# A change to a kernel

A Trainium2 kernel in Tile for eight cores. Each change is traced through the code before it is run; then its result is given, and at the end why.

## The inputs

From the reference program:

~~~python
D_MODEL = 1024
BATCH = 1
SEQ = 512
DEPTH = 1
N_MEM = 256
EPS = 1e-6
MLSTM_HEADS = 4
MLSTM_HEAD_DIM = D_MODEL // MLSTM_HEADS
MLSTM_DIM = MLSTM_HEADS * MLSTM_HEAD_DIM
MLSTM_CHUNK = 128
CONV_WIDTH = 4
SGU_GROUPS = 8
SGU_GROUP_DIM = D_MODEL // SGU_GROUPS
SGU_DIM = SGU_GROUPS * SGU_GROUP_DIM
SGU_CHUNK = 128
N_BRANCH = 2
IN_WIDTHS = (2 * MLSTM_DIM, MLSTM_DIM, MLSTM_DIM, MLSTM_HEADS, MLSTM_HEADS, SGU_DIM, SGU_DIM, N_BRANCH * D_MODEL)
IN_DIM = sum(IN_WIDTHS)
SPLIT_POINTS = tuple(int(s) for s in np.cumsum(IN_WIDTHS)[:-1])
XATTN_HEADS = 4
XATTN_HEAD_DIM = D_MODEL // XATTN_HEADS
XATTN_DIM = XATTN_HEADS * XATTN_HEAD_DIM
MOE_GROUPS = 4
EXPERTS_PER_GROUP = 8
N_EXPERTS = MOE_GROUPS * EXPERTS_PER_GROUP
MOE_TOPK = 2
EXPERT_FF = D_MODEL // 2
MOE_BLOCK = 128
kernel_name = 'hybrid_mlstm_sgu_xattn_hmoe'
~~~

The reference program's inputs, by name, type and shape, before any split over the cores:

~~~text
x: bfloat16 [1, 512, 1024]
mem: bfloat16 [1, 256, 1024]
norm_mix_g: bfloat16 [1, 1024]
w_in: bfloat16 [1, 1024, 8200]
b_gate: bfloat16 [1, 2048]
b_if: bfloat16 [1, 8]
conv_w: bfloat16 [1, 4, 2048]
conv_b: bfloat16 [1, 2048]
mh_norm_g: bfloat16 [1, 1024]
sgu_norm_g: bfloat16 [1, 1024]
w_s: bfloat16 [1, 8, 128, 128]
b_s: bfloat16 [1, 8, 128]
w_out: bfloat16 [1, 1024, 1024]
norm_x_g: bfloat16 [1, 1024]
norm_mem_g: bfloat16 [1, 1024]
w_xq: bfloat16 [1, 1024, 1024]
w_xkv: bfloat16 [1, 1024, 2048]
w_xo: bfloat16 [1, 1024, 1024]
norm_moe_g: bfloat16 [1, 1024]
w_rg: bfloat16 [1, 1024, 4]
b_rg: bfloat16 [1, 4]
w_re: bfloat16 [1, 1024, 32]
b_re: bfloat16 [1, 32]
w1: bfloat16 [1, 32, 1024, 512]
w3: bfloat16 [1, 32, 1024, 512]
w2: bfloat16 [1, 32, 512, 1024]
norm_f_g: bfloat16 [1024]
~~~

## The kernel

This version passes the check below. Parts that the changes do not touch are left out, as marked.

~~~python
import concourse.bass as bass
from concourse import mybir
f32 = mybir.dt.float32
f32r = mybir.dt.float32r
bf16 = mybir.dt.bfloat16
f16 = mybir.dt.float16
AF = mybir.ActivationFunctionType
ALU = mybir.AluOpType
AX = mybir.AxisListType
EPS = 1e-6
P8 = ("core_a", "core_b", "hbm")
GROUPS = [list(range(8))]
CAP = 64
def input_shard_spec():
    return {
        "w_s": (None, P8, None, None),
        "b_s": (None, P8, None),
        "mh_norm_g": (None, P8),
        "sgu_norm_g": (None, P8),
    }
def kernel(tc, ins, outs):
    nc = tc.nc
    V, S, T, G, D = nc.vector, nc.scalar, nc.tensor, nc.gpsimd, nc.sync
# ... lines 24 to 32 left out
    with es:
        cp = es.enter_context(tc.tile_pool(name="cp", bufs=1))
        wp = es.enter_context(tc.tile_pool(name="wp", bufs=13))
        sp = es.enter_context(tc.tile_pool(name="sp", bufs=1))
        tp = es.enter_context(tc.tile_pool(name="tp", bufs=8))
        pm = es.enter_context(tc.tile_pool(name="pm", bufs=4, space=bass.MemoryType.PSUM))
        pt = es.enter_context(tc.tile_pool(name="pt", bufs=2, space=bass.MemoryType.PSUM))
        psm = es.enter_context(tc.tile_pool(name="psm", bufs=2, space=bass.MemoryType.PSUM))
        def W8(shape, dt, name):
            return wp.tile(shape, dt, name=name, tag="W8")
        def W4(shape, dt, name):
            return wp.tile(shape, dt, name=name, tag="W4", bufs=5)
        def W2(shape, dt, name):
            return wp.tile(shape, dt, name=name, tag="W2", bufs=8)
        def t512(dt=f32, name="t512", shape=None):
            return tp.tile(shape or [128, 512], dt, name=name, tag="t512")
        def mm512(name="mm", shape=None):
            return pm.tile(shape or [128, 512], f32, name=name, tag="mm")
        def trp(shape, dt, name="tr"):
            return pt.tile(shape, dt, name=name, tag="tr")
        def smp(shape, name="smp"):
            return psm.tile(shape, f32, name=name, tag="sm")
        from concourse.masks import make_identity
        id32 = cp.tile([128, 128], f32, name="id32")
        make_identity(nc, id32[:])
        id16 = cp.tile([128, 128], bf16, name="id16")
        make_identity(nc, id16[:])
        id16h = cp.tile([128, 128], f16, name="id16h")
        V.tensor_copy(id16h[:], id32[:])
        ones32 = cp.tile([128, 128], f32, name="ones32")
        V.memset(ones32[:], 1.0)
        mhalf = cp.tile([128, 4], f32, name="mhalf")
        V.memset(mhalf[:], -0.5)
        tri32 = cp.tile([128, 128], f32, name="tri32")
        G.affine_select(tri32[:], ones32[:], pattern=[[1, 128]], compare_op=ALU.is_ge, fill=0.0, base=0, channel_multiplier=-1)
        pair32 = cp.tile([128, 128], f32, name="pair32")
# ... lines 69 to 71 left out
        tri64 = cp.tile([128, 128], bf16, name="tri64")
        V.tensor_copy(tri64[:], tri32[:])
        V.memset(tri64[0:64, 64:128], 0.0)
        one64 = cp.tile([128, 128], bf16, name="one64")
# ... lines 76 to 78 left out
        iot = cp.tile([128, 256], bf16, name="iot")
        G.iota(iot[:], pattern=[[1, 256]], base=1, channel_multiplier=0, allow_small_or_imprecise_dtypes=True)
        off = cp.tile([128, 4], f32, name="off")
        G.iota(off[:], pattern=[[CAP, 4]], base=0, channel_multiplier=0, allow_small_or_imprecise_dtypes=True)
        vE = cp.tile([128, 4, 129], f32, name="vE")
# ... lines 84 to 86 left out
        rows = cp.tile([48, 128], bf16, name="rows")
        cw = ins["conv_w"][0]
        wt = wp.tile([128, 8, 264], bf16, name="wt", tag="W4", bufs=5)
        wqk = W8([128, 8, 512], bf16, "wqk")
        memt = wp.tile([128, 2, 1024], bf16, name="memt", tag="W4", bufs=5)
        wkv = wp.tile([128, 2, 8, 128], bf16, name="wkv", tag="W4", bufs=5)
# ... lines 93 to 104 left out
        bif = cp.tile([128, 8], bf16, name="bif")
# ... lines 106 to 118 left out
        bsB = cp.tile([128, 128], bf16, name="bsB")
        D.dma_start(bsB[:], ins["b_s"][0, 0].partition_broadcast(128))
        ws = cp.tile([128, 128], bf16, name="ws")
        D.dma_start(ws[:], ins["w_s"][0, 0])
        xres = cp.tile([128, 512], bf16, name="xres")
        gx = cp.tile([128, 512], bf16, name="gx")
        gm = cp.tile([128, 512], bf16, name="gm")
        gf = cp.tile([128, 512], bf16, name="gf")
        for hf in range(2):
# ... lines 128 to 133 left out
        wr = cp.tile([128, 8, 36], bf16, name="wr")
        D.dma_start(wr[:, :, 0:4], ins["w_rg"][0].rearrange("(k p) c -> p k c", p=128))
        D.dma_start(wr[:, :, 4:36], ins["w_re"][0].rearrange("(k p) c -> p k c", p=128))
        br = cp.tile([128, 36], bf16, name="br")
        D.dma_start(br[:, 0:4], ins["b_rg"][0].partition_broadcast(128))
        D.dma_start(br[:, 4:36], ins["b_re"][0].partition_broadcast(128))
        def load_big(name):
            r = []
            src = ins[name][0].rearrange("(k p) c -> p k c", p=128)
            for q in range(2):
                t = W8([128, 4, 1024], bf16, f"{name}_{q}")
                D.dma_start(t[:], src[:, q * 4:q * 4 + 4, :])
                r.append(t)
            return lambda k: r[k // 4][:, k % 4, :]
        wrm = cp.tile([128, 512], bf16, name="wrm")
        V.memset(wrm[:], 0.0)
        def warm(n):
            ps = smp([128, 512], "warm")
            for _ in range(n):
                T.matmul(ps[:], lhsT=wrm[:, 0:128], rhs=wrm[:], start=True, stop=True)
        def rsqrt_mean(dst, ss, n, tmp):
            w = ss.shape[-1]
            V.tensor_scalar(tmp, ss, 1.0 / n, EPS, op0=ALU.mult, op1=ALU.add)
            G.tensor_tensor(dst, tmp, mhalf[:, 0:w], op=ALU.pow)
        def sumsq(acc, src, on_act, shape):
            junk = tp.tile(shape, bf16, name="junk", tag="junk", bufs=1)
            if on_act:
                S.activation(junk[:], src, AF.Square, accum_out=acc)
            else:
                V.scalar_tensor_tensor(junk[:], src, 1.0, src, op0=ALU.mult, op1=ALU.mult, accum_out=acc)
        def gain_T(src, n, cl, gcol, hi, lo, name):
            W = n * 128
            for k in range(8):
                ps = trp([128, 512], bf16, name + "T") if k % 2 else psm.tile([128, 512], bf16, name=name + "T", tag="sm")
                for j in range(n):
                    T.transpose(ps[:, j * 128:(j + 1) * 128], src[:, j, k * 128:(k + 1) * 128], id16[:])
                gc = cl[:, gcol + k:gcol + k + 1]
                S.activation(hi[:, k, :], ps[:, 0:W], AF.Copy, scale=gc)
                V.scalar_tensor_tensor(lo[:, k, :], ps[:, 0:W], gc, hi[:, k, :], op0=ALU.mult, op1=ALU.subtract)
        man = tc.manual_schedule(engines={mybir.EngineType.DVE, mybir.EngineType.Activation})
        with man:
            cols = cp.tile([128, 40], f32, name="cols")
# ... lines 176 to 181 left out
            cols2 = cp.tile([128, 40], f32, name="cols2")
            ssx = cp.tile([128, 4], f32, name="ssx")
            tmx = cp.tile([128, 4], f32, name="tmx")
            rsx = cp.tile([128, 4], f32, name="rsx")
# ... lines 186 to 188 left out
        def bcast_rows(dst, rs, n, name):
            ps = smp([128, n * 128], name + "p")
            for j in range(n):
                dg = tp.tile([128, 128], f32, name="diag", tag="diag", bufs=2)
                V.tensor_scalar(dg[:], id32[:], rs[:, j:j + 1], None, op0=ALU.mult)
                T.matmul(ps[:, j * 128:(j + 1) * 128], lhsT=ones32[:], rhs=dg[:], start=True, stop=True)
            S.copy(dst, ps[:])
        psA = [mm512(f"psA{j}") for j in range(4)]
        for c0, c1 in ((0, 128), (128, 264)):
# ... lines 198 to 202 left out
        rB = cp.tile([128, 512], f32, name="rB")
# ... lines 204 to 207 left out
        hb = cp.tile([128, 4], f32, name="hb")
# ... lines 209 to 211 left out
        gsv = cp.tile([128, 4, 128], f32, name="gsv")
        ssv = cp.tile([128, 4], f32, name="ssv")
        ifr = cp.tile([128, 4, 8], f32, name="ifr")
# ... lines 215 to 218 left out
        for j in range(4):
            sumsq(ssv[:, j:j + 1], gsv[:, j, :], False, [128, 128])
        def allgather(dst, src, pat="R p f -> S p R f"):
            with tc.collective(replica_groups=GROUPS, shared_outs=[dst], sems=1) as cc:
                (recv,) = cc.sems
                inc = cc.remote_dma_broadcast_einops(dst, src, remote_sem=recv, repeat=pat)
                cc.wait_inc(recv, inc, acquire=[dst])
        AG = dict(repeat="R p f -> S p R f")
        A2A = dict(rearrange="R p S f -> S p R f")
        def exchange(xs):
            with tc.collective(replica_groups=GROUPS, shared_outs=[x_[0] for x_ in xs], sems=len(xs)) as cc:
                sems = list(cc.sems)
                incs = [cc.remote_dma_broadcast_einops(d, s_, remote_sem=r, **kw) for (d, s_, kw), r in zip(xs, sems)]
                for (d, s_, kw), r, inc in zip(xs, sems, incs):
                    cc.wait_inc(r, inc, acquire=[d])
        def alltoall(dst, src, pat="R p S f -> S p R f"):
            with tc.collective(replica_groups=GROUPS, shared_outs=[dst], sems=1) as cc:
                (recv,) = cc.sems
                inc = cc.remote_dma_broadcast_einops(dst, src, remote_sem=recv, rearrange=pat)
                cc.wait_inc(recv, inc, acquire=[dst])
        ssvA = cp.tile([128, 8, 4], f32, name="ssvA")
        allgather(ssvA[:], ssv[:])
        ig = cp.tile([128, 4], f32, name="ig")
        fg = cp.tile([128, 4], f32, name="fg")
        V.tensor_copy(ig[:], ifr[:, :, bass.ds(hsel, 1)].rearrange("p j o -> p (j o)"))
        V.tensor_copy(fg[:], ifr[:, :, bass.ds(hsel + 4, 1)].rearrange("p j o -> p (j o)"))
        lf = cp.tile([128, 4], f32, name="lf")
        t0 = cp.tile([128, 4], f32, name="t0")
# ... lines 247 to 250 left out
        lfc = cp.tile([128, 4], f32, name="lfc")
# ... lines 252 to 255 left out
        def qk(c):
# ... lines 257 to 259 left out
            raw = tp.tile([128, 515], f32, name="raw", tag="raw", bufs=2)
# ... lines 261 to 270 left out
        gate_t = {}
        def proj(i):
            ps = mm512(f"psg{i}")
            for k in range(8):
# ... lines 275 to 291 left out
        Fc = cp.tile([128, 4], f32, name="Fc")
        V.tensor_copy(Fc[:], psF[:])
        ac = cp.tile([128, 4], f32, name="ac")
# ... lines 295 to 299 left out
        zrow = tp.tile([1, 512], f32, name="zrow", tag="raw", bufs=2)
        V.memset(zrow[:], 0.0)
        Mrow = tp.tile([1, 512], f32, name="Mrow", tag="raw", bufs=2)
        V.tensor_tensor_scan(Mrow[:], psr[0:1, :], zrow[:], 0.0, op0=ALU.max, op1=ALU.max)
        go = proj(1)
        ssm = cp.tile([128, 2], f32, name="ssm")
        rsm = cp.tile([128, 2], f32, name="rsm")
        tmm = cp.tile([128, 2], f32, name="tmm")
# ... lines 308 to 310 left out
        rBm = cp.tile([128, 256], f32, name="rBm")
# ... lines 312 to 315 left out
        MB = t512(f32, "MB")
# ... lines 317 to 320 left out
        enm = cp.tile([128, 4], f32, name="enm")
        V.tensor_tensor(enm[:], psm4[:], Fc[:], op=ALU.add)
        S.activation(enm[:], enm[:], AF.Exp, scale=-1.0)
        PT = []
        for j in range(4):
            W = 512 - 128 * j
            E = t512(f32, "E")
# ... lines 328 to 337 left out
        ssh = cp.tile([128, 4], f32, name="ssh")
        for i in range(4):
# ... lines 340 to 342 left out
            den = tp.tile([128, 1], f32, name="den", tag="den", bufs=4)
# ... lines 344 to 348 left out
        sshA = cp.tile([128, 8, 4], f32, name="sshA")
# ... lines 350 to 353 left out
        wsT = cp.tile([128, 128], f32, name="wsT")
        wsm = cp.tile([128, 128], bf16, name="wsm")
# ... lines 356 to 359 left out
        ssv2 = cp.tile([128, 4], f32, name="ssv2")
        V.tensor_reduce(ssv2[:], ssvA[:].rearrange("p r j -> p j r"), axis=AX.X, op=ALU.add)
        rsv = cp.tile([128, 4], f32, name="rsv")
        tmv = cp.tile([128, 4], f32, name="tmv")
        rsqrt_mean(rsv[:], ssv2[:], 1024, tmv[:])
        psmix = mm512("psmix")
        for j in range(4):
            vn = tp.tile([128, 128], f32, name="vn", tag="diag", bufs=2)
            V.tensor_scalar(vn[:], gsv[:, j, :], rsv[:, j:j + 1], None, op0=ALU.mult)
            T.matmul(psmix[:, j * 128:(j + 1) * 128], lhsT=vn[:], rhs=wsT[:], start=True, stop=True)
        bsh = cp.tile([128, 128], f32, name="bsh")
# ... lines 371 to 379 left out
        ssh2 = cp.tile([128, 4], f32, name="ssh2")
        V.tensor_tensor(ssh2[:].unsqueeze(1), sshA[:, bass.ds(hsel * 2, 1), :], sshA[:, bass.ds(hsel * 2 + 1, 1), :], op=ALU.add)
        rsh = cp.tile([128, 4], f32, name="rsh")
        tmh = cp.tile([128, 4], f32, name="tmh")
# ... lines 384 to 404 left out
        yrcv = cp.tile([128, 8, 2, 64], bf16, name="yrcv")
# ... lines 406 to 420 left out
        w1t, w3t, w2t = [], [], []
        def load_expert(e, after):
            for lst, nm, w, af in zip((w1t, w3t, w2t), ("w1", "w3", "w2"), (512, 512, 1024), after):
                t = W8([128, 4096 // w, w], bf16, f"{nm}_{e}")
                if af is not None:
                    G.tensor_copy(t[0:1, 0, 0:1], af)
                D.dma_start(t[:], ins[nm][0, bass.ds(pid + 8 * e, 1)].rearrange("o (k p) c -> p (o k) c", p=128))
                lst.append(t)
        load_expert(0, [None] * 3)
        load_expert(1, [yrcv[0:1, 0, 0, 0:1]] * 3)
        load_expert(2, [yrcv[0:1, 0, 0, 0:1]] * 3)
        def gemm_res(name, ident, res):
            ps = mm512(name)
            T.matmul(ps[:], lhsT=ident, rhs=res, start=True, stop=True)
            return ps
        def gemm_half(lhs, w, ps):
            for k in range(8):
                for l in range(2):
                    for hf in range(2):
                        T.matmul(ps[hf * 64:(hf + 1) * 64, :], lhsT=lhs[:, k, l, :], rhs=w(k)[:, hf * 512:(hf + 1) * 512],
                                 start=False, stop=True, skip_group_check=True)
            return ps
        def rms_pair(s1, name):
            pp = smp([128, 1], name + "p")
            T.matmul(pp[:], lhsT=pair32[:], rhs=s1[:], start=True, stop=True)
            r = cp.tile([128, 1], f32, name=name + "r")
            rsqrt_mean(r[:], pp[:], 1024, s1[:])
            return r
        def hilo_T(ps_in, gain, name, s1):
            o = W2([128, 2, 4, 2, 64], bf16, name)
            xs = []
            for q in range(2):
                xg = t512(f32, f"{name}g{q}", [128, 256])
                V.tensor_tensor(xg[:], ps_in[:, q * 256:(q + 1) * 256], gain[:, q * 256:(q + 1) * 256], op=ALU.mult)
                xs.append(xg)
            sumsq(s1[:], ps_in[:], True, [128, 512])
            for q in range(2):
                ps = trp([128, 512], f32, name + "T")
                for c in range(2):
                    T.transpose(ps[:, c * 128:(c + 1) * 128], xs[q][:, c * 128:(c + 1) * 128], id32[:])
                pv = ps[:, 0:256].rearrange("p (c h t) -> p h c t", c=2, h=2)
                S.copy(o[:, :, 2 * q:2 * q + 2, 0, :], pv)
                V.tensor_tensor(o[:, :, 2 * q:2 * q + 2, 1, :], pv, o[:, :, 2 * q:2 * q + 2, 0, :], op=ALU.subtract)
            return o[:].rearrange("p h c l t -> p (h c) l t"), xs
        pso = gemm_half(yrcv, wo, gemm_res("pso", id16[:], xres[:]))
        x1 = cp.tile([128, 512], f32, name="x1")
        with tc.manual_schedule(engines={mybir.EngineType.DVE, mybir.EngineType.Activation}):
            s1 = cp.tile([128, 1], f32, name="r1s")
            xqT, _ = hilo_T(pso, gx, "xqT", s1)
            r1 = rms_pair(s1, "r1")
            S.copy(x1[:], pso[:])
        nr1 = cp.tile([128, 2], f32, name="nr1")
        V.tensor_scalar(nr1[:, 0:1], r1[:], 1.0 / 16.0, None, op0=ALU.mult)
        V.tensor_scalar(nr1[:, 1:2], r1[:], -1.0 / 16.0, None, op0=ALU.mult)
        qx = [W2([128, 4, 64], f32, f"qx{g}") for g in range(2)]
        for g in range(2):
            psq = mm512(f"psq{g}", [128, 4, 128])
            for c in range(4):
                for k in range(8):
                    T.matmul(psq[:, c, :], lhsT=wxq(k)[:, (4 * g + c) * 128:(4 * g + c + 1) * 128], rhs=xqT[:, k].rearrange("p l t -> p (l t)"), start=(k == 0), stop=(k == 7))
            S.copy(qx[g][:], psq[:, :, 64:128])
            V.tensor_tensor(qx[g][:], psq[:, :, 0:64], qx[g][:], op=ALU.add)
        prT = []
        psx = gemm_res("psx", id32[:], x1[:])
        for hp in range(2):
            pss = mm512("pss")
            for dt_ in range(2):
                for hh in range(2):
                    R = 2 * (2 * hp + hh) + dt_
                    T.matmul(pss[hh * 64:(hh + 1) * 64, 0:256], lhsT=qx[hp][:, R % 4, :], rhs=kr[:, R, :], start=(dt_ == 0), stop=(dt_ == 1))
            mx = cp.tile([128, 2], f32, name=f"mx{hp}")
            V.tensor_reduce(mx[:, 0:1], pss[:, 0:256], axis=AX.X, op=ALU.max)
            V.tensor_tensor(mx[:, 1:2], mx[:, 0:1], nr1[:, 1:2], op=ALU.mult)
            pe = W2([128, 256], f32, f"pe{hp}")
            pr = cp.tile([128, 256], f16, name=f"pr{hp}")
            sm = cp.tile([128, 1], f32, name=f"sm{hp}")
            S.activation(pe[:], pss[:, 0:256], AF.Exp, scale=nr1[:, 0:1], bias=mx[:, 1:2], accum_out=sm[:])
            V.reciprocal(sm[:], sm[:])
            V.tensor_scalar(pr[:], pe[:], sm[:], None, op0=ALU.mult)
            psp = trp([128, 512], f16, "psp")
            for b in range(2):
                T.transpose(psp[:, b * 128:(b + 1) * 128], pr[:, b * 128:(b + 1) * 128], id16h[:])
            pT = cp.tile([128, 256], f16, name=f"prT{hp}")
            V.tensor_copy(pT[:], psp[:, 0:256])
            prT.append(pT)
        ao = W2([128, 8, 2, 64], bf16, "ao")
        for hp in range(2):
            psa = mm512("psa", [128, 4, 128])
            for r in range(4):
                R = 4 * hp + r
                hh = r // 2
                vv = vr[:, R, :].bitcast(f16).rearrange("p (l m c) -> p l m c", l=2, m=2)
                for mt in range(2):
                    for l in range(2):
                        T.matmul(psa[:, r, 0:64], lhsT=vv[:, l, mt, :], rhs=prT[hp][:, mt * 128 + hh * 64:mt * 128 + hh * 64 + 64],
                                 start=(mt == 0 and l == 0), stop=(mt == 1 and l == 1))
            hs = slice(4 * hp, 4 * hp + 4)
            S.copy(ao[:, hs, 0, :], psa[:, :, 0:64])
            V.tensor_tensor(ao[:, hs, 1, :], psa[:, :, 0:64], ao[:, hs, 0, :], op=ALU.subtract)
        psx = gemm_half(ao, wxo, psx)
        x2 = cp.tile([128, 512], f32, name="x2")
        with tc.manual_schedule(engines={mybir.EngineType.DVE, mybir.EngineType.Activation}):
            s2 = cp.tile([128, 1], f32, name="r2s")
            xmT, xms = hilo_T(psx, gm, "xmT", s2)
            r2 = rms_pair(s2, "r2")
            xsend = W2([128, 256], f32, "xsend")
            for q in range(2):
                S.activation(xsend[:, q * 128:(q + 1) * 128].bitcast(bf16), xms[q][:], AF.Copy, scale=r2[:])
            S.copy(x2[:], psx[:])
        xrcv = [W4([128, 8, 128], f32, f"xrcv{q}") for q in range(2)]
        psl = smp([128, 36], "psl")
        for k in range(8):
            for l in range(2):
                for hf in range(2):
                    T.matmul(psl[hf * 64:(hf + 1) * 64, :], lhsT=xmT[:, k, l, :], rhs=wr[:, k, :], start=(k == 0 and l == 0), stop=(k == 7 and l == 1))
        lg = cp.tile([128, 36], f32, name="lg")
        V.scalar_tensor_tensor(lg[:], psl[:], r2[:], br[:], op0=ALU.mult, op1=ALU.add)
        gmx = cp.tile([128, 1], f32, name="gmx")
        ngm = cp.tile([128, 1], f32, name="ngm")
        V.tensor_reduce(gmx[:], lg[:, 0:4], axis=AX.X, op=ALU.max)
        V.tensor_scalar(ngm[:], gmx[:], -1.0, None, op0=ALU.mult)
        gex = cp.tile([128, 4], f32, name="gex")
        gsm = cp.tile([128, 1], f32, name="gsm")
        S.activation(gex[:], lg[:, 0:4], AF.Exp, bias=ngm[:], accum_out=gsm[:])
        gad = cp.tile([128, 4], f32, name="gad")
        V.tensor_scalar(gad[:], lg[:, 0:4], gmx[:], -1e30, op0=ALU.is_lt, op1=ALU.mult)
        em = cp.tile([128, 32], f32, name="em")
        V.tensor_tensor(em[:].rearrange("p (g e) -> p g e", g=4), lg[:, 4:36].rearrange("p (g e) -> p g e", g=4), gad[:].unsqueeze(2).to_broadcast([128, 4, 8]), op=ALU.add)
        top = cp.tile([128, 8], f32, name="top")
        V.max(top[:], em[:])
        mk = cp.tile([128, 32], f32, name="mk")
        V.tensor_scalar(mk[:], em[:], top[:, 1:2], None, op0=ALU.is_ge)
        mrcv = cp.tile([128, 8, 32], f32, name="mrcv")
        dv = cp.tile([128, 1], f32, name="dv")
        V.tensor_tensor(dv[:], top[:, 1:2], top[:, 0:1], op=ALU.subtract)
        ev = cp.tile([128, 1], f32, name="ev")
        S.activation(ev[:], dv[:], AF.Exp)
        den = cp.tile([128, 1], f32, name="deng")
        V.scalar_tensor_tensor(den[:], ev[:], 1.0, gsm[:], op0=ALU.add, op1=ALU.mult)
        w1g = cp.tile([128, 2], f32, name="w1g")
        V.reciprocal(w1g[:, 0:1], den[:])
        V.tensor_tensor(w1g[:, 1:2], w1g[:, 0:1], ev[:], op=ALU.mult)
        gt = cp.tile([128, 32], f32, name="gt")
        gb_ = cp.tile([128, 32], f32, name="gb_")
        V.tensor_scalar(gb_[:], em[:], top[:, 1:2], w1g[:, 1:2], op0=ALU.is_equal, op1=ALU.mult)
        V.tensor_scalar(gt[:], em[:], top[:, 0:1], w1g[:, 0:1], op0=ALU.is_equal, op1=ALU.mult)
        V.tensor_tensor(gt[:], gt[:], gb_[:], op=ALU.add)
        grcv = cp.tile([128, 8, 32], f32, name="grcv")
        exchange([(xrcv[0][:], xsend[:, 0:128], AG), (mrcv[:], mk[:], AG), (xrcv[1][:], xsend[:, 128:256], AG), (grcv[:], gt[:], AG)])
        load_expert(3, [grcv[0:1, 0, 0:1]] * 3)
        xall = [t[:].bitcast(bf16) for t in xrcv]
        msk = cp.tile([128, 8, 4], bf16, name="msk")
        V.tensor_copy(msk[:].unsqueeze(3), mrcv[:].rearrange("p r (i c) -> p r i c", c=8)[:, :, :, bass.ds(pid, 1)])
        psP = smp([128, 8, 4], "psP")
        T.matmul(psP[:], lhsT=tri64[:], rhs=msk[:], start=True, stop=True)
        for R in range(7):
            T.matmul(psP[:, R + 1:8, :], lhsT=one64[:], rhs=msk[:, R:R + 1, :].to_broadcast([128, 7 - R, 4]), start=False, stop=True, skip_group_check=True)
        ok = cp.tile([128, 8, 4], f32, name="ok")
        posS = cp.tile([128, 8, 4], f32, name="posS")
        V.scalar_tensor_tensor(ok[:], psP[:], CAP + 0.5, msk[:], op0=ALU.is_lt, op1=ALU.mult)
        sl4 = cp.tile([128, 8, 4], f32, name="sl4")
        V.tensor_tensor(sl4[:], psP[:], off[:].unsqueeze(1).to_broadcast([128, 8, 4]), op=ALU.add)
        V.tensor_tensor(sl4[:], sl4[:], ok[:], op=ALU.mult)
        sl = cp.tile([128, 8], f32, name="sl")
        V.tensor_reduce(sl[:], sl4[:], axis=AX.X, op=ALU.add)
        oh = W4([128, 8, 256], bf16, "oh")
        og = W4([64, 8, 256], bf16, "og")
        for R in range(8):
            V.tensor_scalar(oh[:, R, :], iot[:], sl[:, R:R + 1], None, op0=ALU.is_equal)
        Gs = cp.tile([128, 8, 4], f32, name="Gs")
        V.tensor_copy(Gs[:].unsqueeze(3), grcv[:].rearrange("p r (i c) -> p r i c", c=8)[:, :, :, bass.ds(pid, 1)])
        gsel = cp.tile([128, 8], f32, name="gsel")
        V.tensor_reduce(gsel[:], Gs[:], axis=AX.X, op=ALU.add)
        for R in range(8):
            G.tensor_scalar(og[:, R, :], iot[0:64, :], sl[0:64, R:R + 1], gsel[0:64, R:R + 1], op0=ALU.is_equal, op1=ALU.mult)
        xgT = W4([128, 8, 256], bf16, "xgT")
        for c in range(4):
            pp = [mm512(f"psg{h}") for h in range(2)]
            for R in range(8):
                for h in range(2):
                    hs = slice(h * 64, h * 64 + 64)
                    T.matmul(pp[h][:, 0:256], lhsT=xall[c // 2][hs, R, (c % 2) * 128:(c % 2) * 128 + 128], rhs=oh[hs, R, :], start=(R == 0), stop=(R == 7))
            S.copy(xgT[:, c, :], pp[0][:, 0:256])
            V.tensor_copy(xgT[:, 4 + c, :], pp[1][:, 0:256])
        yall = W4([128, 2, 1024], bf16, "yall")
        S.copy(posS[:], psP[:])
        cm = cp.tile([128, 4], bf16, name="cm")
        with nc.allow_low_precision("counts of at most 8 are exact in bf16"):
            V.tensor_reduce(cm[:], msk[:].rearrange("p r e -> p e r"), axis=AX.X, op=ALU.add)
        psC = smp([128, 4], "psC")
        T.matmul(psC[:], lhsT=one64[:], rhs=cm[:], start=True, stop=True)
        cmx = cp.tile([128, 1], f32, name="cmx")
        V.tensor_reduce(cmx[:], psC[:], axis=AX.X, op=ALU.max)
        cmi = cp.tile([128, 1], mybir.dt.int32, name="cmi")
        V.tensor_copy(cmi[:], cmx[:])
        nmax = nc.values_load(cmi[0:1, 0:1], min_val=0, max_val=512)
        ovf = W8([128, 8, 512], bf16, "ovf")
        G.memset(ovf[:], 0.0)
        base = cp.tile([128, 1], f32, name="base")
        V.memset(base[:], float(CAP))
        off32 = cp.tile([128, 4], f32, name="off32")
        G.iota(off32[:], pattern=[[32, 4]], base=0, channel_multiplier=0, allow_small_or_imprecise_dtypes=True)
        GT, hh = [], []
        for g in range(2):
            p1, p3 = mm512("p1"), mm512("p3")
            for p, w in ((p1, w1t), (p3, w3t)):
                for k in range(8):
                    for e in range(2):
                        T.matmul(p[e * 64:(e + 1) * 64, :], lhsT=xgT[:, k, (2 * g + e) * 64:(2 * g + e + 1) * 64], rhs=w[2 * g + e][:, k, :], start=(k == 0), stop=(k == 7))
            s1 = t512(f32, "s1")
            S.activation(s1[:], p1[:], AF.Silu)
            hh_ = t512(bf16, "hh_")
            V.tensor_tensor(hh_[:], s1[:], p3[:], op=ALU.mult)
            hh.append(hh_)
        for g in range(2):
            pg = trp([128, 512], bf16, "pg")
            for R in range(8):
                T.transpose(pg[:, R * 64:(R + 1) * 64], og[:, R, g * 128:(g + 1) * 128], id16[0:64, 0:64])
            gte = W2([128, 512], bf16, f"GT{g}")
            V.tensor_copy(gte[:], pg[:])
            GT.append(gte)
        for g in range(2):
            ph = trp([128, 512], bf16, "ph")
            for f in range(4):
                T.transpose(ph[:, f * 128:(f + 1) * 128], hh[g][:, f * 128:(f + 1) * 128], id16[:])
            hT = t512(bf16, "hT")
            V.tensor_copy(hT[:], ph[:])
            for hf in range(2):
                py = mm512("py")
                for f in range(4):
                    for e in range(2):
                        T.matmul(py[e * 64:(e + 1) * 64, :], lhsT=hT[:, f * 128 + e * 64:f * 128 + e * 64 + 64], rhs=w2t[2 * g + e][:, f, hf * 512:(hf + 1) * 512], start=(f == 0), stop=(f == 3))
                (S.copy if hf else V.tensor_copy)(yall[:, g, hf * 512:(hf + 1) * 512], py[:])
        with tc.For_i(CAP, nmax, 32):
            tq = cp.tile([128, 8, 4], f32, name="tq")
            V.tensor_scalar(tq[:], posS[:], base[:], None, op0=ALU.subtract)
            okq = cp.tile([128, 8, 4], f32, name="okq")
            V.scalar_tensor_tensor(okq[:], tq[:], 0.5, msk[:], op0=ALU.is_gt, op1=ALU.mult)
            V.scalar_tensor_tensor(okq[:], tq[:], 32.5, okq[:], op0=ALU.is_lt, op1=ALU.mult)
            V.tensor_tensor(tq[:], tq[:], off32[:].unsqueeze(1).to_broadcast([128, 8, 4]), op=ALU.add)
            V.tensor_tensor(tq[:], tq[:], okq[:], op=ALU.mult)
            sq = cp.tile([128, 8], f32, name="sq")
            V.tensor_reduce(sq[:], tq[:], axis=AX.X, op=ALU.add)
            V.tensor_scalar(base[:], base[:], 32.0, None, op0=ALU.add)
            oq = W2([128, 8, 128], bf16, "oq")
            gq = W2([64, 8, 128], bf16, "gq")
            for R in range(8):
                V.tensor_scalar(oq[:, R, :], iot[:, 0:128], sq[:, R:R + 1], None, op0=ALU.is_equal)
                G.tensor_scalar(gq[:, R, :], iot[0:64, 0:128], sq[0:64, R:R + 1], gsel[0:64, R:R + 1], op0=ALU.is_equal, op1=ALU.mult)
            xq = W2([128, 8, 128], bf16, "xq")
            for c in range(4):
                pp = [mm512(f"psq{h}") for h in range(2)]
                for R in range(8):
                    for h in range(2):
                        hs = slice(h * 64, h * 64 + 64)
                        T.matmul(pp[h][:, 0:128], lhsT=xall[c // 2][hs, R, (c % 2) * 128:(c % 2) * 128 + 128], rhs=oq[hs, R, :], start=(R == 0), stop=(R == 7))
                S.copy(xq[:, c, :], pp[0][:, 0:128])
                V.tensor_copy(xq[:, 4 + c, :], pp[1][:, 0:128])
            pgq = trp([128, 512], bf16, "pgq")
            for R in range(8):
                T.transpose(pgq[:, R * 64:(R + 1) * 64], gq[:, R, :], id16[0:64, 0:64])
            GTq = W2([128, 512], bf16, "GTq")
            V.tensor_copy(GTq[:], pgq[:])
            p1, p3 = mm512("p1q"), mm512("p3q")
            for p, w in ((p1, w1t), (p3, w3t)):
                for k in range(8):
                    for e in range(4):
                        T.matmul(p[e * 32:(e + 1) * 32, :], lhsT=xq[:, k, e * 32:(e + 1) * 32], rhs=w[e][:, k, :], start=(k == 0), stop=(k == 7), tile_position=(0, e * 32))
            s1 = t512(f32, "s1q")
            S.activation(s1[:], p1[:], AF.Silu)
            hq = t512(bf16, "hq")
            V.tensor_tensor(hq[:], s1[:], p3[:], op=ALU.mult)
            ph = trp([128, 512], bf16, "phq")
            for f in range(4):
                T.transpose(ph[:, f * 128:(f + 1) * 128], hq[:, f * 128:(f + 1) * 128], id16[:])
            hT = t512(bf16, "hTq")
            V.tensor_copy(hT[:], ph[:])
            yq = W2([128, 1024], bf16, "yq")
            for hf in range(2):
                py = mm512("pyq")
                for f in range(4):
                    for e in range(4):
                        T.matmul(py[e * 32:(e + 1) * 32, :], lhsT=hT[:, f * 128 + e * 32:f * 128 + e * 32 + 32], rhs=w2t[e][:, f, hf * 512:(hf + 1) * 512], start=(f == 0), stop=(f == 3), tile_position=(0, e * 32))
                (S.copy if hf else V.tensor_copy)(yq[:, hf * 512:(hf + 1) * 512], py[:])
            for R in range(8):
                ps = mm512("pcq")
                for hf in range(2):
                    T.matmul(ps[hf * 64:(hf + 1) * 64, :], lhsT=GTq[:, R * 64:(R + 1) * 64], rhs=yq[:, hf * 512:(hf + 1) * 512], start=True, stop=True)
                V.tensor_tensor(ovf[:, R, :], ps[:], ovf[:, R, :], op=ALU.add)
        rpt = []
        for q in range(2):
            part = W4([128, 8, 256], bf16, f"part{q}")
            rp = W4([128, 8, 256], bf16, f"rpt{q}")
            for R2 in range(4):
                ps = mm512("pc")
                for i in range(2):
                    R = 2 * R2 + i
                    for g in range(2):
                        for hf in range(2):
                            T.matmul(ps[hf * 64:(hf + 1) * 64, i * 256:(i + 1) * 256], lhsT=GT[g][:, R * 64:(R + 1) * 64],
                                     rhs=yall[:, g, hf * 512 + q * 256:hf * 512 + q * 256 + 256], start=(g == 0), stop=(g == 1))
                V.tensor_tensor(part[:, 2 * R2:2 * R2 + 2, :], ps[:].rearrange("p (r c) -> p r c", r=2), ovf[:, 2 * R2:2 * R2 + 2, q * 256:(q + 1) * 256], op=ALU.add)
            alltoall(rp[:], part[:])
            rpt.append(rp)
        ss3 = cp.tile([128, 2], f32, name="ss3")
        psf = []
        for q in range(2):
            ps = mm512(f"psf{q}")
            T.matmul(ps[:, 0:256], lhsT=id32[:], rhs=x2[:, q * 256:(q + 1) * 256], start=True, stop=True)
            for R in range(8):
                T.matmul(ps[:, 0:256], lhsT=id16[:], rhs=rpt[q][:, R, :], start=False, stop=True, skip_group_check=True)
            sumsq(ss3[:, q:q + 1], ps[:, 0:256], True, [128, 256])
            psf.append(ps)
        pp3 = smp([128, 1], "pp3")
        for q in range(2):
            T.matmul(pp3[:], lhsT=pair32[:], rhs=ss3[:, q:q + 1], start=(q == 0), stop=(q == 1))
        r3 = cp.tile([128, 1], f32, name="r3")
        tm3 = cp.tile([128, 1], f32, name="tm3")
        rsqrt_mean(r3[:], pp3[:], 1024, tm3[:])
        ov = out[0].rearrange("(r t) d -> t r d", t=64)
        for q in range(2):
            fin = W2([128, 256], bf16, f"fin{q}")
            V.scalar_tensor_tensor(fin[:], psf[q][:, 0:256], r3[:], gf[:, q * 256:(q + 1) * 256], op0=ALU.mult, op1=ALU.mult)
            fall = W4([128, 8, 256], bf16, f"fall{q}")
            allgather(fall[:], fin[:])
            for hf in range(2):
                c0 = hf * 512 + q * 256
                (D if hf else S).dma_start(ov[:, :, c0:c0 + 256], fall[hf * 64:(hf + 1) * 64, :, :])
~~~

## The check

Each version is built for the chip and then run in the instruction-level simulator with its race detector on. The run must end, and the outputs must be finite and agree with the reference within bounds. A version can fail by a data race, a semaphore race, a deadlock, NaN or inf, wrong values, a read of memory that it has not written, or a refusal by the build. The simulator fills memory that was never written with NaN and refuses most reads of bytes that still belong to an earlier tile. Tile gives a tile its slot at its first write; tiles of one tag take their slots in the order in which the code first writes them, while other ready work may be reordered; a deadlock over slots is found when the kernel is built. The race detector takes semaphore waits and drains, with what follows from them, as order. Queue order serves between TensorE's matmuls and transposes, except in the row-tile case below; on another engine it does not order a compute instruction's write after an earlier compute instruction's read, whatever the distance. It also counts as data races, when nothing orders them, two engines on one PSUM bank and 32-partition quadrant, reads included; two matmuls from different row tiles of one tiling mode into one bank and quadrant; and two Pool instructions in which different Q7 cores both read or both write the same 16 partitions, the cores being counted from each operand's start partition. A wait on an engine's compute instruction covers its earlier compute instructions. Most reads of SBUF or PSUM bytes last written under another tensor's name are refused, padding included.

## Change 1, to the kernel above

~~~diff
--- before.py
+++ after.py
@@ -576,7 +576,6 @@
         for R in range(7):
             T.matmul(psP[:, R + 1:8, :], lhsT=one64[:], rhs=msk[:, R:R + 1, :].to_broadcast([128, 7 - R, 4]), start=False, stop=True, skip_group_check=True)
         ok = cp.tile([128, 8, 4], f32, name="ok")
-        posS = cp.tile([128, 8, 4], f32, name="posS")
         V.scalar_tensor_tensor(ok[:], psP[:], CAP + 0.5, msk[:], op0=ALU.is_lt, op1=ALU.mult)
         sl4 = cp.tile([128, 8, 4], f32, name="sl4")
         V.tensor_tensor(sl4[:], psP[:], off[:].unsqueeze(1).to_broadcast([128, 8, 4]), op=ALU.add)
@@ -592,18 +591,8 @@
         gsel = cp.tile([128, 8], f32, name="gsel")
         V.tensor_reduce(gsel[:], Gs[:], axis=AX.X, op=ALU.add)
         for R in range(8):
-            G.tensor_scalar(og[:, R, :], iot[0:64, :], sl[0:64, R:R + 1], gsel[0:64, R:R + 1], op0=ALU.is_equal, op1=ALU.mult)
-        xgT = W4([128, 8, 256], bf16, "xgT")
-        for c in range(4):
-            pp = [mm512(f"psg{h}") for h in range(2)]
-            for R in range(8):
-                for h in range(2):
-                    hs = slice(h * 64, h * 64 + 64)
-                    T.matmul(pp[h][:, 0:256], lhsT=xall[c // 2][hs, R, (c % 2) * 128:(c % 2) * 128 + 128], rhs=oh[hs, R, :], start=(R == 0), stop=(R == 7))
-            S.copy(xgT[:, c, :], pp[0][:, 0:256])
-            V.tensor_copy(xgT[:, 4 + c, :], pp[1][:, 0:256])
-        yall = W4([128, 2, 1024], bf16, "yall")
-        S.copy(posS[:], psP[:])
+            V.tensor_scalar(og[:, R, :], iot[0:64, :], sl[0:64, R:R + 1], gsel[0:64, R:R + 1], op0=ALU.is_equal, op1=ALU.mult)
+        posS = cp.tile([128, 8, 4], f32, name="posS")
         cm = cp.tile([128, 4], bf16, name="cm")
         with nc.allow_low_precision("counts of at most 8 are exact in bf16"):
             V.tensor_reduce(cm[:], msk[:].rearrange("p r e -> p e r"), axis=AX.X, op=ALU.add)
@@ -613,115 +602,120 @@
         V.tensor_reduce(cmx[:], psC[:], axis=AX.X, op=ALU.max)
         cmi = cp.tile([128, 1], mybir.dt.int32, name="cmi")
         V.tensor_copy(cmi[:], cmx[:])
+        S.copy(posS[:], psP[:])
         nmax = nc.values_load(cmi[0:1, 0:1], min_val=0, max_val=512)
-        ovf = W8([128, 8, 512], bf16, "ovf")
-        G.memset(ovf[:], 0.0)
-        base = cp.tile([128, 1], f32, name="base")
-        V.memset(base[:], float(CAP))
-        off32 = cp.tile([128, 4], f32, name="off32")
-        G.iota(off32[:], pattern=[[32, 4]], base=0, channel_multiplier=0, allow_small_or_imprecise_dtypes=True)
-        GT, hh = [], []
-        for g in range(2):
+        def gather(dst, ohs, w):
+            for c in range(4):
+                pp = [mm512(f"psg{h}") for h in range(2)]
+                for R in range(8):
+                    for h in range(2):
+                        hs = slice(h * 64, h * 64 + 64)
+                        T.matmul(pp[h][:, 0:w], lhsT=xall[c // 2][hs, R, (c % 2) * 128:(c % 2) * 128 + 128], rhs=ohs[hs, R, :], start=(R == 0), stop=(R == 7))
+                S.copy(dst[:, c, :], pp[0][:, 0:w])
+                V.tensor_copy(dst[:, 4 + c, :], pp[1][:, 0:w])
+        def up(xT, es_):
+            n = 128 // len(es_)
             p1, p3 = mm512("p1"), mm512("p3")
             for p, w in ((p1, w1t), (p3, w3t)):
                 for k in range(8):
-                    for e in range(2):
-                        T.matmul(p[e * 64:(e + 1) * 64, :], lhsT=xgT[:, k, (2 * g + e) * 64:(2 * g + e + 1) * 64], rhs=w[2 * g + e][:, k, :], start=(k == 0), stop=(k == 7))
+                    for i, (e, c0) in enumerate(es_):
+                        T.matmul(p[i * n:(i + 1) * n, :], lhsT=xT[:, k, c0:c0 + n], rhs=w[e][:, k, :], start=(k == 0), stop=(k == 7), tile_position=(0, i * n))
             s1 = t512(f32, "s1")
             S.activation(s1[:], p1[:], AF.Silu)
             hh_ = t512(bf16, "hh_")
             V.tensor_tensor(hh_[:], s1[:], p3[:], op=ALU.mult)
-            hh.append(hh_)
-        for g in range(2):
+            return hh_
+        def gateT(src, c0):
             pg = trp([128, 512], bf16, "pg")
             for R in range(8):
-                T.transpose(pg[:, R * 64:(R + 1) * 64], og[:, R, g * 128:(g + 1) * 128], id16[0:64, 0:64])
-            gte = W2([128, 512], bf16, f"GT{g}")
+                T.transpose(pg[:, R * 64:(R + 1) * 64], src[:, R, c0:c0 + 128], id16[0:64, 0:64])
+            gte = W2([128, 512], bf16, "GT")
             V.tensor_copy(gte[:], pg[:])
-            GT.append(gte)
-        for g in range(2):
+            return gte
+        def down(hh_, es_, dst):
+            n = 128 // len(es_)
             ph = trp([128, 512], bf16, "ph")
             for f in range(4):
-                T.transpose(ph[:, f * 128:(f + 1) * 128], hh[g][:, f * 128:(f + 1) * 128], id16[:])
+                T.transpose(ph[:, f * 128:(f + 1) * 128], hh_[:, f * 128:(f + 1) * 128], id16[:])
             hT = t512(bf16, "hT")
             V.tensor_copy(hT[:], ph[:])
             for hf in range(2):
                 py = mm512("py")
                 for f in range(4):
-                    for e in range(2):
-                        T.matmul(py[e * 64:(e + 1) * 64, :], lhsT=hT[:, f * 128 + e * 64:f * 128 + e * 64 + 64], rhs=w2t[2 * g + e][:, f, hf * 512:(hf + 1) * 512], start=(f == 0), stop=(f == 3))
-                (S.copy if hf else V.tensor_copy)(yall[:, g, hf * 512:(hf + 1) * 512], py[:])
-        with tc.For_i(CAP, nmax, 32):
+                    for i, (e, _) in enumerate(es_):
+                        T.matmul(py[i * n:(i + 1) * n, :], lhsT=hT[:, f * 128 + i * n:f * 128 + i * n + n], rhs=w2t[e][:, f, hf * 512:(hf + 1) * 512], start=(f == 0), stop=(f == 3), tile_position=(0, i * n))
+                (S.copy if hf else V.tensor_copy)(dst[:, hf * 512:(hf + 1) * 512], py[:])
+        off32 = cp.tile([128, 4], f32, name="off32")
+        G.iota(off32[:], pattern=[[32, 4]], base=0, channel_multiplier=0, allow_small_or_imprecise_dtypes=True)
+        base = cp.tile([128, 1], f32, name="base")
+        V.memset(base[:], float(CAP))
+        def next_slots():
             tq = cp.tile([128, 8, 4], f32, name="tq")
+            okq = cp.tile([128, 8, 4], f32, name="okq")
+            sq = cp.tile([128, 8], f32, name="sq")
             V.tensor_scalar(tq[:], posS[:], base[:], None, op0=ALU.subtract)
-            okq = cp.tile([128, 8, 4], f32, name="okq")
             V.scalar_tensor_tensor(okq[:], tq[:], 0.5, msk[:], op0=ALU.is_gt, op1=ALU.mult)
             V.scalar_tensor_tensor(okq[:], tq[:], 32.5, okq[:], op0=ALU.is_lt, op1=ALU.mult)
             V.tensor_tensor(tq[:], tq[:], off32[:].unsqueeze(1).to_broadcast([128, 8, 4]), op=ALU.add)
             V.tensor_tensor(tq[:], tq[:], okq[:], op=ALU.mult)
-            sq = cp.tile([128, 8], f32, name="sq")
             V.tensor_reduce(sq[:], tq[:], axis=AX.X, op=ALU.add)
             V.tensor_scalar(base[:], base[:], 32.0, None, op0=ALU.add)
             oq = W2([128, 8, 128], bf16, "oq")
             gq = W2([64, 8, 128], bf16, "gq")
             for R in range(8):
                 V.tensor_scalar(oq[:, R, :], iot[:, 0:128], sq[:, R:R + 1], None, op0=ALU.is_equal)
-                G.tensor_scalar(gq[:, R, :], iot[0:64, 0:128], sq[0:64, R:R + 1], gsel[0:64, R:R + 1], op0=ALU.is_equal, op1=ALU.mult)
+                V.tensor_scalar(gq[:, R, :], iot[0:64, 0:128], sq[0:64, R:R + 1], gsel[0:64, R:R + 1], op0=ALU.is_equal, op1=ALU.mult)
             xq = W2([128, 8, 128], bf16, "xq")
-            for c in range(4):
-                pp = [mm512(f"psq{h}") for h in range(2)]
-                for R in range(8):
-                    for h in range(2):
-                        hs = slice(h * 64, h * 64 + 64)
-                        T.matmul(pp[h][:, 0:128], lhsT=xall[c // 2][hs, R, (c % 2) * 128:(c % 2) * 128 + 128], rhs=oq[hs, R, :], start=(R == 0), stop=(R == 7))
-                S.copy(xq[:, c, :], pp[0][:, 0:128])
-                V.tensor_copy(xq[:, 4 + c, :], pp[1][:, 0:128])
-            pgq = trp([128, 512], bf16, "pgq")
-            for R in range(8):
-                T.transpose(pgq[:, R * 64:(R + 1) * 64], gq[:, R, :], id16[0:64, 0:64])
-            GTq = W2([128, 512], bf16, "GTq")
-            V.tensor_copy(GTq[:], pgq[:])
-            p1, p3 = mm512("p1q"), mm512("p3q")
-            for p, w in ((p1, w1t), (p3, w3t)):
-                for k in range(8):
-                    for e in range(4):
-                        T.matmul(p[e * 32:(e + 1) * 32, :], lhsT=xq[:, k, e * 32:(e + 1) * 32], rhs=w[e][:, k, :], start=(k == 0), stop=(k == 7), tile_position=(0, e * 32))
-            s1 = t512(f32, "s1q")
-            S.activation(s1[:], p1[:], AF.Silu)
-            hq = t512(bf16, "hq")
-            V.tensor_tensor(hq[:], s1[:], p3[:], op=ALU.mult)
-            ph = trp([128, 512], bf16, "phq")
-            for f in range(4):
-                T.transpose(ph[:, f * 128:(f + 1) * 128], hq[:, f * 128:(f + 1) * 128], id16[:])
-            hT = t512(bf16, "hTq")
-            V.tensor_copy(hT[:], ph[:])
-            yq = W2([128, 1024], bf16, "yq")
-            for hf in range(2):
-                py = mm512("pyq")
-                for f in range(4):
-                    for e in range(4):
-                        T.matmul(py[e * 32:(e + 1) * 32, :], lhsT=hT[:, f * 128 + e * 32:f * 128 + e * 32 + 32], rhs=w2t[e][:, f, hf * 512:(hf + 1) * 512], start=(f == 0), stop=(f == 3), tile_position=(0, e * 32))
-                (S.copy if hf else V.tensor_copy)(yq[:, hf * 512:(hf + 1) * 512], py[:])
-            for R in range(8):
-                ps = mm512("pcq")
-                for hf in range(2):
-                    T.matmul(ps[hf * 64:(hf + 1) * 64, :], lhsT=GTq[:, R * 64:(R + 1) * 64], rhs=yq[:, hf * 512:(hf + 1) * 512], start=True, stop=True)
-                V.tensor_tensor(ovf[:, R, :], ps[:], ovf[:, R, :], op=ALU.add)
-        rpt = []
-        for q in range(2):
-            part = W4([128, 8, 256], bf16, f"part{q}")
-            rp = W4([128, 8, 256], bf16, f"rpt{q}")
-            for R2 in range(4):
-                ps = mm512("pc")
-                for i in range(2):
-                    R = 2 * R2 + i
-                    for g in range(2):
+            gather(xq, oq, 128)
+            return xq, gq
+        PAIR = [[(0, 0), (1, 64)], [(2, 128), (3, 192)]]
+        QUAD = [(e, e * 32) for e in range(4)]
+        part = [W4([128, 8, 256], bf16, f"part{q}") for q in range(2)]
+        def experts(extra):
+            groups = list(PAIR)
+            hh = [up(xgT, g) for g in groups]
+            GT = [gateT(og, g * 128) for g in range(2)]
+            if extra:
+                xq, gq = next_slots()
+                hh.append(up(xq, QUAD))
+                GT.append(gateT(gq, 0))
+                groups.append(QUAD)
+            ys = []
+            for h_, g in zip(hh, groups):
+                y_ = W2([128, 1024], bf16, "ye")
+                down(h_, g, y_)
+                ys.append(y_)
+            for q in range(2):
+                for R2 in range(4):
+                    ps = mm512("pc")
+                    for i in range(2):
+                        R = 2 * R2 + i
+                        for g in range(len(ys)):
+                            for hf in range(2):
+                                T.matmul(ps[hf * 64:(hf + 1) * 64, i * 256:(i + 1) * 256], lhsT=GT[g][:, R * 64:(R + 1) * 64],
+                                         rhs=ys[g][:, hf * 512 + q * 256:hf * 512 + q * 256 + 256], start=(g == 0), stop=(g == len(ys) - 1))
+                    (S.copy if R2 % 2 else V.tensor_copy)(part[q][:, 2 * R2:2 * R2 + 2, :], ps[:].rearrange("p (r c) -> p r c", r=2))
+        xgT = W4([128, 8, 256], bf16, "xgT")
+        gather(xgT, oh, 256)
+        with tc.If(nmax > CAP) as over:
+            experts(True)
+            with tc.If(nmax > CAP + 32):
+                with tc.For_i(CAP + 32, nmax, 32):
+                    xq, gq = next_slots()
+                    h_ = up(xq, QUAD)
+                    G_ = gateT(gq, 0)
+                    y_ = W2([128, 1024], bf16, "ye")
+                    down(h_, QUAD, y_)
+                    for R in range(8):
+                        ps = mm512("pcq")
                         for hf in range(2):
-                            T.matmul(ps[hf * 64:(hf + 1) * 64, i * 256:(i + 1) * 256], lhsT=GT[g][:, R * 64:(R + 1) * 64],
-                                     rhs=yall[:, g, hf * 512 + q * 256:hf * 512 + q * 256 + 256], start=(g == 0), stop=(g == 1))
-                V.tensor_tensor(part[:, 2 * R2:2 * R2 + 2, :], ps[:].rearrange("p (r c) -> p r c", r=2), ovf[:, 2 * R2:2 * R2 + 2, q * 256:(q + 1) * 256], op=ALU.add)
-            alltoall(rp[:], part[:])
-            rpt.append(rp)
+                            T.matmul(ps[hf * 64:(hf + 1) * 64, :], lhsT=G_[:, R * 64:(R + 1) * 64], rhs=y_[:, hf * 512:(hf + 1) * 512], start=True, stop=True)
+                        for q in range(2):
+                            V.tensor_tensor(part[q][:, R, :], ps[:, q * 256:(q + 1) * 256], part[q][:, R, :], op=ALU.add)
+        with over.Else():
+            experts(False)
+        rpt = [W4([128, 8, 256], bf16, f"rpt{q}") for q in range(2)]
+        exchange([(rpt[q][:], part[q][:], A2A) for q in range(2)])
         ss3 = cp.tile([128, 2], f32, name="ss3")
         psf = []
         for q in range(2):
@@ -738,11 +732,12 @@
         tm3 = cp.tile([128, 1], f32, name="tm3")
         rsqrt_mean(r3[:], pp3[:], 1024, tm3[:])
         ov = out[0].rearrange("(r t) d -> t r d", t=64)
+        fin = [W2([128, 256], bf16, f"fin{q}") for q in range(2)]
+        fall = [W4([128, 8, 256], bf16, f"fall{q}") for q in range(2)]
         for q in range(2):
-            fin = W2([128, 256], bf16, f"fin{q}")
-            V.scalar_tensor_tensor(fin[:], psf[q][:, 0:256], r3[:], gf[:, q * 256:(q + 1) * 256], op0=ALU.mult, op1=ALU.mult)
-            fall = W4([128, 8, 256], bf16, f"fall{q}")
-            allgather(fall[:], fin[:])
+            V.scalar_tensor_tensor(fin[q][:], psf[q][:, 0:256], r3[:], gf[:, q * 256:(q + 1) * 256], op0=ALU.mult, op1=ALU.mult)
+        exchange([(fall[q][:], fin[q][:], AG) for q in range(2)])
+        for q in range(2):
             for hf in range(2):
                 c0 = hf * 512 + q * 256
-                (D if hf else S).dma_start(ov[:, :, c0:c0 + 256], fall[hf * 64:(hf + 1) * 64, :, :])
+                (D if hf else S).dma_start(ov[:, :, c0:c0 + 256], fall[q][hf * 64:(hf + 1) * 64, :, :])
~~~

### Trace

1. The diff, hunk by hunk.
   - Hunk 1: the `posS` tile call moves down.
   - Hunk 2: the `og` fill moves from Pool to the Vector engine. The xgT gather and `yall` (W4) leave this spot, and the `S.copy(posS[:], psP[:])` moves after `cmi`.
   - Hunk 3: `ovf` (W8) goes. The expert code becomes `gather`, `up`, `gateT`, `down`, `next_slots` and `experts`. Tags: mm, tr, t512, W2 (`GT`, `ye`, `oq`, `gq`, `xq`), and cp (`tq`, `okq`, `sq`). `part` is two W4 tiles, created together. `For_i` becomes `If(nmax > CAP)` with an inner `If` and `For_i`, plus an `Else`. Two alltoalls become one `exchange` into `rpt` (W4).
   - Hunk 4: `fin` (W2) and `fall` (W4) are created as lists, with one exchange for both.

2. Hunk 1 and the posS move. `psP` and `psC` are the two tiles of tag `sm` (bufs=2). `psC` is written before `S.copy(posS[:], psP[:])`. Does a third `sm` tile come between them? The next one is `pp3`, after the branches. `psP` takes one slot and `psC` the other, and `posS` is written before `next_slots` reads it. The line `S.copy(posS[:], psP[:])` stands outside the `If`, so this closes.

3. The `og` fill on the Vector engine. Operands: `iot[0:64, :]` bf16, output `og` bf16, pointer scalars `sl[0:64, R:R + 1]` and `gsel[0:64, R:R + 1]`, both f32. The Trainium skill's page on DVE scalar operands asks two pointer scalars to share a dtype, and these do. All operands start at partition 0. `sl` and `gsel` are written by earlier reduces. The same holds for `gq` with `sq` and `gsel`. Legal.

4. The arithmetic of the branches. With `nmax` = 60, `Else` runs `experts(False)` with two groups, and slots up to 64 are covered. With `nmax` = 90, `experts(True)` handles positions 65..96 at base 64; `nmax > 96` is false. With `nmax` = 130, the loop starts at 96 with base already 96, then runs at 128: two trips, covering 97..128 and 129..160. The counts agree with `base[:] + 32` in each `next_slots`.

5. PSUM flags in `experts`. For `ps`, i=0, the loop runs g=0..len-1 with `start=(g == 0)`, hf in separate quadrants; only then does i=1 start at columns 256:512. Does the i=1 start damage i=0? That group is finished by then, and the start clears bits, not data. In `up` with QUAD, four 32-partition outputs are four quadrants, and in PAIR two 64-partition outputs are disjoint quadrant pairs. `tile_position=(0, i * n)` equals the output's start partition. Closes.

6. Tag W2, bufs=8, inside the `If`. First writes in order: GT0, GT1, oq, gq, xq, GT2, ye0, ye1, ye2, which is nine. `oq` ends with `gather`, `xq` with `up`, and `gq` with `gateT`, all before the first `ye` write and all inside the same block. The live set at ye2 is 3 GT + 3 ye = 6. The inner loop uses oq, gq, xq, GT, ye. `xsend` ended at the earlier exchange. Closes.

7. Tag mm, bufs=4. `gather` takes pairs, `up` takes p1 and p3, `down` takes py, then pc and pcq; each is consumed before many more are needed. Tag W8, bufs=13: twelve expert tiles remain live through both branches, and `ovf` is gone. Closes.

8. Tag W4, bufs=5 (`tag="W4", bufs=5`). First writes from the expert exchange on, in code order: xrcv0, xrcv1 (exchange), oh, og, xgT (gather), part0, part1, rpt0, rpt1, fall0, fall1. After `gather(xgT, oh, 256)` all five slots have been taken: xrcv0, xrcv1, oh, og, xgT. Which of these are finished when the branches begin?
   - `oh`: its last reader is `gather(xgT, oh, 256)`, before the `If`. Free.
   - `xgT`: read by `hh = [up(xgT, g) for g in groups]` in `experts(True)` and again in `experts(False)` under `over.Else()`.
   - `og`: read by `GT = [gateT(og, g * 128) for g in range(2)]`, in both branches again.
   - `xrcv0`, `xrcv1`: read through `xall` by `gather(xq, oq, 128)` in `experts(True)` and in the `For_i` below it.

9. Walk through the `If` branch. `part[0]` is created early, but its slot comes at its first write, the q=0, R2=0 copy `part[q][:, 2 * R2:2 * R2 + 2, :]`. It takes the slot that `oh` left. The q=1, R2=0 copy then first-writes `part[1]` and needs a slot.
   - A release waits for all of the tile's accessors. `og` and `xgT` have accessors in the `Else` block, which follows the `If` block as a whole; instructions inside these blocks do not interleave with those outside.
   - `xrcv0` and `xrcv1` have accessors in the `For_i(CAP + 32, nmax, 32)` that stands later in the same branch.
   - `part0` itself is read by the exchange after both branches.
   So no slot can come free before the write of `part[1]`.

10. Could reordering help? `part[1]`'s first write would have to follow the `Else` reads of `og` or `xgT`, yet it lies in the `If` block that precedes them. It cannot follow the `For_i` gathers either, because the loop body itself reads `part[q][:, R, :]` for q=1 in `V.tensor_tensor(part[q][:, R, :], ...)`. If the allocation were instead hoisted ahead of the `If`, the count is still xrcv0, xrcv1, og, xgT, part0, part1: six tiles over five slots. The previous version avoided this because `xgT`, `og` and `xrcv` had all been read, loop included, by the time `part0` was written: no `Else` held a second reader. The runtime value of `nmax` plays no part, since the slots are handed out at build time.

11. Remaining places. `exchange` of the parts has two semaphores from `sems=len(xs)` and one wait per receive, with the `A2A` keyword `rearrange` as `alltoall` used. At that point part0, part1, rpt0, rpt1 are four W4 tiles. `fall0` and `fall1` then need part slots, free after the exchange. `fin` tiles are W2, written by the Vector engine and sent only afterwards. The output DMAs read `fall[q]` after `wait_inc`. Nothing there fails earlier.

12. Weighing. Arithmetic, PSUM use, operand rules and the W2 rotation hold on the printed lines. The W4 rotation does not: the first write of `part[1]` waits for a slot held by tiles whose last reads come only after that write. This is certain on every schedule and is met during the build. The forecast is a deadlock over slots of tag W4.

Verdict before the run: it deadlocks (chance of passing: 6 in 100).

### Result

The version deadlocked.

~~~text
concourse.bass_interp.DeadlockException: Deadlock detected!
Tile part1_1417 (needed by I-1957, InstTensorCopy from kernel.py::697) is waiting for a slot of tag 'W4' of pool 'wp' (bufs=5); all of that tag's slots are held by og_1367, part0_1416, xgT_1418, xrcv0_1261, xrcv1_1262.
If the tiles on a line above must be live at the same time, raise bufs= for their tag or give some of them another tag.
Core 0, ins I-2000, BassTileConditionalBlock from kernel.py::702 deadlocked waiting for instruction I-1985, InstTensorCopy from kernel.py::697 to complete in instruction I-2000
Core 0, ins I-2000, BassTileConditionalBlock from kernel.py::702 deadlocked waiting for instruction I-1999, InstTensorCopy from kernel.py::697 to complete in instruction I-2000
Core 0, ins I-2927, BassTileRelease from test.py::544 deadlocked waiting for instruction I-1957, InstTensorCopy from kernel.py::697 to complete in instruction I-2927
Core 0, ins I-2928, BassTileRelease from test.py::544 deadlocked waiting for instruction I-1971, InstTensorCopy from kernel.py::697 to complete in instruction I-2928
Core 0 deadlocked waiting for tile slot part1_1417 (space=SB, bytes=540672, tag=Some("W4_wp_105")) in instruction I-1957
Core 0 deadlocked waiting for tile slot part1_1417 (space=SB, bytes=540672, tag=Some("W4_wp_105")) in instruction I-1971
~~~

## Trying a fix

Steps 8 to 10 found this fault: part1_1417 needs a sixth W4 slot for I-1957 while og, part0, xgT, xrcv0 and xrcv1 hold all five. The waits of I-2000, I-2927 and I-2928 follow from it. Both parts can share the W8 slot that ovf left.

~~~diff
--- before.py
+++ after.py
@@ -671,5 +671,6 @@
         PAIR = [[(0, 0), (1, 64)], [(2, 128), (3, 192)]]
         QUAD = [(e, e * 32) for e in range(4)]
-        part = [W4([128, 8, 256], bf16, f"part{q}") for q in range(2)]
+        parts = W8([128, 2, 8, 256], bf16, "parts")
+        part = [parts[:, q, :, :] for q in range(2)]
         def experts(extra):
             groups = list(PAIR)
~~~

`parts` takes 2 * 8 * 256 bf16 values, 8192 bytes per partition, exactly what `ovf` took, so no space is added. Twelve expert tiles plus `parts` fill the 13 W8 slots. W4 then holds at most five tiles until the branches end, and `rpt` comes later. The remaining risk is a fault behind the deadlock, in the nested branches and loop or in the exchange from views of one tile; the printed lines show none. Chance of passing: 77 in 100.

The patched version passed the check.

The run confirms that with both halves of `part` in one `W8` tile the kernel is built, ends and agrees with the reference; the patched version was not run on a chip. The patch cures the fault for the check. It gives up the separate release of the two halves and takes the thirteenth `W8` slot. The other hunks were run only together with this line, so none is proven alone.

## Why change 1 failed

The deciding rule comes from the given Tile facts and the message: a tile gets its slot at its first write and keeps it until all its accessors are done. Reads in a later `Else` arm or in a nested loop count among them, and the build stops when a write waits for a slot that only instructions which must come after that write can free. Before change 1 no `Else` existed, and `og`, `xgT` and `xall` had their last reads before `part` was written.

On a chip. The build stops while the instructions are being ordered, so no program exists and nothing reaches a chip.

The trace in hindsight. Steps 8 to 10 decided it: their list of holders and their count hold. Step 11 is false in "`fall0` and `fall1` then need part slots": the four tiles it counts leave one of five slots free, so `fall0` needs none of them, and `rpt0` and `rpt1` have been read by the `psf` matmuls before either is written. The result settles the question in step 10 about reordering: the scheduler found no way out. The patched version, which keeps the branches and the lists of step 11, passed, so the check raised no objection to `W2`, `mm` or the PSUM flags there.

To carry over. When straight-line code is split into `If` and `Else` arms, recount each rotating tag at every tile's first write inside an arm, and count as live every written tile that is still used later: in that arm, in a nested loop, in a later arm or after the join, and also every tile written before the `If` and used in either arm, since it keeps its slot until the whole `If` and `Else` has ended.
